# A change to a kernel

A Trainium2 kernel in Tile. Each change is traced through the code before it is run; then its result is given, and at the end why.

## The inputs

From the reference program:

~~~python
D_MODEL = 1024
BATCH = 1
SEQ = 1024
DEPTH = 1
D_MIX = D_MODEL
ATTN_HEADS = 8
ATTN_KV_HEADS = 2
ATTN_HEAD_DIM = 64
ATTN_GROUP = ATTN_HEADS // ATTN_KV_HEADS
WINDOW = 128
BLOCK = 128
N_BUCKETS = 32
MAX_DISTANCE = 128
GDN_HEADS = 4
GDN_HEAD_DIM = 128
CONV_K = 5
CHUNK = 64
N_DIR = 2
D_FF = 4 * D_MODEL
EPS = 1e-6
ATTN_Q = ATTN_HEADS * ATTN_HEAD_DIM
ATTN_KV = ATTN_KV_HEADS * ATTN_HEAD_DIM
GDN_W = GDN_HEADS * GDN_HEAD_DIM
D_IN = ATTN_Q + 2 * ATTN_KV + 4 * GDN_W + 2 * N_DIR * GDN_HEADS
SPLIT_POINTS = (ATTN_Q,
                ATTN_Q + ATTN_KV,
                ATTN_Q + 2 * ATTN_KV,
                ATTN_Q + 2 * ATTN_KV + 3 * GDN_W,
                ATTN_Q + 2 * ATTN_KV + 4 * GDN_W,
                ATTN_Q + 2 * ATTN_KV + 4 * GDN_W + N_DIR * GDN_HEADS)
kernel_name = "hymba_swa_gdn_relu2_encoder"
_drawn_inputs = setup_inputs
def setup_inputs(seed: int = 0) -> dict:
    key = jax.random.key(seed)
    ks = jax.random.split(key, 16)
    nrm = lambda k, shape, scale: jax.random.normal(k, shape, dtype=jnp.float32) * scale
    gain = lambda k, shape: 1.0 + 0.02 * jax.random.normal(k, shape, dtype=jnp.float32)
    dt = jnp.exp(jax.random.uniform(ks[7], (DEPTH, N_DIR, GDN_HEADS), minval=math.log(1e-3), maxval=math.log(1e-1)))
    return {
        "x": nrm(ks[0], (BATCH, SEQ, D_MODEL), 1.0),
        "norm_mix_w": gain(ks[1], (DEPTH, D_MODEL)),
        "w_in": nrm(ks[2], (DEPTH, D_MODEL, D_IN), D_MODEL ** -0.5),
        "rel_bias": nrm(ks[3], (N_BUCKETS, ATTN_HEADS), 0.5),
        "attn_sink": nrm(ks[4], (DEPTH, ATTN_HEADS), 1.0),
        "conv_w": nrm(ks[5], (DEPTH, CONV_K, 3 * GDN_W), CONV_K ** -0.5),
        "gdn_a_log": jnp.log(jax.random.uniform(ks[6], (DEPTH, N_DIR, GDN_HEADS), minval=1.0, maxval=16.0)),
        "gdn_dt_bias": dt + jnp.log(-jnp.expm1(-dt)),
        "gdn_norm_w": gain(ks[8], (DEPTH, GDN_HEAD_DIM)),
        "w_out": nrm(ks[9], (DEPTH, D_MIX, D_MODEL), D_MIX ** -0.5),
        "norm_ffn_w": gain(ks[10], (DEPTH, D_MODEL)),
        "w_ffn_in": nrm(ks[11], (DEPTH, D_MODEL, D_FF), D_MODEL ** -0.5),
        "w_ffn_out": nrm(ks[12], (DEPTH, D_FF, D_MODEL), D_FF ** -0.5),
        "norm_final_w": gain(ks[13], (D_MODEL,)),
    }
def setup_inputs(seed=0):
    import zlib
    import numpy as np
    out = dict(_drawn_inputs(seed))
    spreads = {}
    factors = {'norm_mix_w': 3.943,
     'attn_sink': 64.0,
     'gdn_norm_w': 6.504,
     'norm_ffn_w': 11.493,
     'norm_final_w': 20.031,
     'rel_bias': 3.047}
    for name, (base, spread) in spreads.items():
        noise = np.random.default_rng([zlib.crc32(name.encode()), seed]).standard_normal(out[name].shape)
        drawn = base * np.exp(spread * noise) if base else spread * noise
        out[name] = __import__('jax').numpy.asarray(drawn.astype(out[name].dtype))
    for name, factor in factors.items():
        out[name] = (out[name] * factor).astype(out[name].dtype)
    return out
~~~

## The kernel

This version passes the check below. Parts that the changes do not touch are left out, as marked.

~~~python
import numpy as np
import concourse.bass as bass
import concourse.tile as tile
from concourse import mybir
from concourse.masks import make_identity
F32 = mybir.dt.float32
F32R = mybir.dt.float32r
BF16 = mybir.dt.bfloat16
AF = mybir.ActivationFunctionType
ALU = mybir.AluOpType
AX = mybir.AxisListType
P = 128
SEQ = 1024
D = 1024
NT = SEQ // P
NK = D // P
HALF = 512
GH = 4
DFF = 4096
EPS = 1e-6
WINDOW = 128
NBUCKETS = 32
MAXDIST = 128
NEG = -1e30
C_AQ, C_AK, C_AV = 0, 512, 640
C_GQ, C_GK, C_GV, C_Z, C_AB = 768, 1280, 1792, 2304, 2816
PG_BUFS = 29
def bucket_onehot():
# ... lines 29 to 40 left out
    return out
def weave(*streams):
    live = [[0.0, i, g, w] for i, (g, w) in enumerate(streams)]
    while live:
        s = min(live, key=lambda e: (e[0], e[1]))
        try:
            s[0] += next(s[2]) / s[3]
        except StopIteration:
            live.remove(s)
def run(gen):
    for _ in gen:
        pass
def chain(*gens):
    for g in gens:
        yield from g
class Block:
    def __init__(self, tc, io, dbg=None):
        self.tc, self.nc, self.io = tc, tc.nc, io
        self.dbg = dbg or (lambda name, ap: None)
        self.n = 0
    def name(self, tag):
        self.n += 1
        return f"{tag}_{self.n}"
    def buf(self, tag, bufs, shape, dt=F32):
        return self.pool.tile(list(shape), dt, name=self.name(tag), tag=tag, bufs=bufs)
    def pg(self, shape=(P, SEQ), dt=F32):
        return self.buf("pg", PG_BUFS, shape, dt)
    def sc(self, shape=(P, SEQ), dt=F32):
        return self.buf("sc", 4, shape, dt)
    def wr(self, shape=(P, 4, 256), dt=F32):
        return self.buf("wr", 4, shape, dt)
    def wh(self, shape=(P, SEQ), dt=F32R):
        return self.buf("wh", 3, shape, dt)
    def wl(self, shape=(P, SEQ), dt=F32R):
        return self.buf("wl", 3, shape, dt)
    def pt(self, shape=(P, HALF), dt=F32):
        return self.buf("pt", 10, shape, dt)
    def small(self, shape, bufs=4, tag="sm"):
        return self.buf(tag, bufs, shape)
    def ps(self, tag, shape=(P, HALF)):
        return self.psum.tile(list(shape), F32, name=self.name(tag), tag=tag, bufs=4)
    def split(self, raw, h, l):
        nc = self.nc
        nc.scalar.copy(out=h, in_=raw)
        nc.gpsimd.tensor_tensor(out=l, in0=raw, in1=h.bitcast(F32), op=ALU.subtract)
    def mm3(self, ps, wh, wl, xh, xl, first, last):
        nc = self.nc
        nc.tensor.matmul(ps, wh, xh, start=first, stop=False)
        nc.tensor.matmul(ps, wh, xl, start=False, stop=False)
        nc.tensor.matmul(ps, wl, xh, start=False, stop=last)
    def setup(self):
        nc, io, c = self.nc, self.io, self.const
        t = lambda name, shape, dt=F32: c.tile(list(shape), dt, name=name)
# ... lines 94 to 112 left out
    def setup2(self):
        nc, io, c = self.nc, self.io, self.const
        t = lambda name, shape, dt=F32: c.tile(list(shape), dt, name=name)
# ... lines 116 to 119 left out
        for d, (cm, step) in enumerate(((-1, 1), (1, -1))):
# ... lines 121 to 144 left out
    def rstd(self, ss, out):
        nc = self.nc
        nc.gpsimd.tensor_scalar(out=ss, in0=ss, scalar1=1.0 / D, scalar2=EPS, op0=ALU.mult, op1=ALU.add)
        nc.gpsimd.tensor_tensor(out=out, in0=ss, in1=self.nhalf_exp[:, :1], op=ALU.pow)
    def load_x(self, t):
        x = self.pg((P, D))
        self.nc.sync.dma_start(out=x, in_=self.io["x"][0, t * P:(t + 1) * P, :])
        return x
    def norm_rows(self, x, dst=None):
        nc = self.nc
        ss, rs = self.small((P, 1)), self.small((P, 1))
        xs = dst if dst is not None else x
        scr = self.pt((P, D), BF16)
        nc.scalar.activation(out=scr, in_=x, func=AF.Square, accum_out=ss)
        self.rstd(ss, rs)
        nc.vector.tensor_scalar(out=xs, in0=x, scalar1=rs, scalar2=None, op0=ALU.mult)
        return xs
    def transpose_split(self, rows, w, pstag):
        nc = self.nc
        out = []
        for k in range(NK):
            ps = self.ps(pstag)
            for i in range(4):
                nc.tensor.transpose(ps[:, i * P:(i + 1) * P], rows[i][:, k * P:(k + 1) * P], self.ident)
            t = self.pg((P, 2, HALF), F32R)
            nc.scalar.activation(out=t[:, 0], in_=ps, func=AF.Copy, scale=w[:, k:k + 1])
            nc.vector.scalar_tensor_tensor(out=t[:, 1], in0=ps, scalar=w[:, k:k + 1], in1=t[:, 0].bitcast(F32),
                                           op0=ALU.mult, op1=ALU.subtract)
            out.append(t)
        return out
    def load_w(self, srcs):
        raws = []
        for kh in range(2):
            raw = self.wr()
            for sl, ap in srcs(kh):
                self.nc.sync.dma_start(out=raw[:, :, sl], in_=ap)
            raws.append(raw)
        return raws
    def w_cols(self, w, c0, n):
        return lambda kh: [(slice(0, n), w[kh * 512:(kh + 1) * 512, c0:c0 + n].rearrange("(k p) c -> p k c", p=P))]
    def split_w(self, raws, view):
        h, l = self.wh((P, NK, P)), self.wl((P, NK, P))
        for kh in range(2):
            self.split(view(raws[kh]), h[:, 4 * kh:4 * kh + 4, :], l[:, 4 * kh:4 * kh + 4, :])
        return h, l
    def gemm(self, ws, xs, pstag):
        ps = self.ps(pstag)
        for k in range(NK):
            self.mm3(ps, ws[0][:, k, :], ws[1][:, k, :], xs[k][:, 0], xs[k][:, 1], k == 0, k == NK - 1)
        return ps
    def pair(self, raws, order=None):
        ws = []
        for half in range(2):
            for i in range(2):
                if half == 0:
                    ws.append(self.split_w(raws, lambda r: r[:, :, i * P:(i + 1) * P]))
                yield i, half, self.gemm(ws[i], self.xt[half], "psA")
    def load_ab(self):
        raw = self.wr((P, NK, 16))
        self.nc.sync.dma_start(out=raw, in_=self.io["w_in"][0, :, C_AB:C_AB + 16].rearrange("(k p) c -> p k c", p=P))
        return raw
# ... lines 206 to 231 left out
    def gates(self, ps):
        nc = self.nc
        c = self.const
        mk = lambda name: c.tile([P, NT, 8], F32, name=name)
        tmp = lambda: self.small((P, NT, 8), bufs=6, tag="gt")
        vt = nc.vector
        bc = lambda a: a.unsqueeze(1).to_broadcast([P, NT, 8])
        u, nb = tmp(), tmp()
        vt.tensor_tensor(out=u, in0=ps[:, :, 0:8], in1=bc(self.dtb), op=ALU.add)
# ... lines 241 to 261 left out
        vt.tensor_scalar(out=g, in0=g, scalar1=-1.0, scalar2=None, op0=ALU.mult)
        self.dbg("g", g)
        self.dbg("beta", self.beta)
        gps = self.ps("psB", (P, 2, NT, 8))
        for d in range(2):
            sl = slice(4 * d, 4 * d + 4)
            nc.tensor.matmul(gps[:, 0, :, sl], self.tri[d], g[:, :, sl], start=True, stop=True)
        nc.tensor.matmul(gps[:, 1], self.ones, g, start=True, stop=True)
        gc2 = self.small((P, 2, NT, 8), bufs=1, tag="gc2")
        self.ngc, self.egc, self.negc, self.egl, self.ew = (mk(n) for n in ("ngc", "egc", "negc", "egl", "ew"))
        for r in range(2):
# ... lines 273 to 281 left out
        self.g12 = c.tile([P, P], BF16, name="g12")
        self.g3 = c.tile([64, P], BF16, name="g3")
        rr = self.sc((P, 4, P))
        r1, b1 = rr[:, 0, :], rr[:, 1, :]
        nc.scalar.copy(out=self.g12, in_=tp)
# ... lines 287 to 290 left out
        b2h = c.tile([64, P], BF16, name="b2h")
        vt.tensor_copy(out=b2h, in_=r1[0:64, :])
        vt.tensor_copy(out=b2b, in_=b2h)
        vt.tensor_tensor(out=self.g3, in0=r1[0:64, :], in1=b2b, op=ALU.subtract)
        self.cc, self.w2 = mk("cc"), mk("w2")
        self.dbg("ngc", self.ngc)
        self.dbg("egl", self.egl)
    def conv_silu(self, ct, raw, out):
        nc = self.nc
        acc = self.sc((P, SEQ))
        w = self.conv[:, ct, :]
        nc.vector.tensor_scalar(out=acc, in0=raw[:, 2:2 + SEQ], scalar1=w[:, 2:3], scalar2=None, op0=ALU.mult)
        for j in (0, 1, 3, 4):
            nc.vector.scalar_tensor_tensor(out=acc, in0=raw[:, j:j + SEQ], scalar=w[:, j:j + 1], in1=acc,
                                           op0=ALU.mult, op1=ALU.add)
        nc.scalar.activation(out=out, in_=acc, func=AF.Silu)
    def proj_conv(self, c0, kind, raws=None):
        nc = self.nc
        for p in range(2):
            if raws is None:
                raws = self.load_w(self.w_cols(self.io["w_in"][0], c0 + 256 * p, 256))
            bufs = []
            for i, half, ps in self.pair(raws):
                if half == 0:
                    raw = self.sc((P, SEQ + 4))
                    nc.gpsimd.memset(raw[:, 0:2], 0.0)
                    nc.gpsimd.memset(raw[:, SEQ + 2:SEQ + 4], 0.0)
                    bufs.append(raw)
                raw = bufs[i]
                nc.scalar.copy(out=raw[:, 2 + half * HALF:2 + (half + 1) * HALF], in_=ps)
                yield
                if half == 1:
                    h = 2 * p + i
                    ct = {"q": 0, "k": 4, "v": 8}[kind] + h
                    out = self.sc() if kind == "v" else self.pg()
                    self.conv_silu(ct, raw, out)
                    getattr(self, "head_" + kind)(h, out)
            raws = None
    def transposed(self, src, half, tag="psB"):
        nc = self.nc
        ps = self.ps(tag, (P, 4, P))
        for i in range(4):
            o = half * HALF + i * P
            nc.tensor.transpose(ps[:, i, :], src[:, o:o + P], self.ident)
        return ps
    def sumsq(self, ps, dst):
        scr = self.small((P, P), bufs=2, tag="scr")
        for i in range(4):
            self.nc.scalar.activation(out=scr, in_=ps[:, i, :], func=AF.Square, accum_out=dst[:, i:i + 1])
    def head_k(self, h, out):
        nc = self.nc
        self.kT[h] = out
        for half in range(2):
            ps = self.transposed(out, half)
            self.sumsq(ps, self.ssk[:, h, 4 * half:4 * half + 4])
            kt = self.pt((P, 4, P))
            nc.vector.tensor_copy(out=kt, in_=ps)
            nc.sync.dma_start(out=self.kvd[4 * half:4 * half + 4, :, 0, h, :].rearrange("c t d -> t c d"), in_=kt)
# ... lines 349 to 356 left out
    def head_q(self, h, out):
        self.qT[h] = out
        for half in range(2):
            ps = self.transposed(out, half)
            self.sumsq(ps, self.ssq[:, h, 4 * half:4 * half + 4])
    def head_v(self, h, out):
        nc = self.nc
        for half in range(2):
            ps = self.transposed(out, half)
            v = self.pt((P, 4, P))
            sl = slice(4 * half, 4 * half + 4)
            nc.vector.tensor_tensor(out=v, in0=ps, in1=self.irk[:, h, sl].unsqueeze(2).to_broadcast([P, 4, P]), op=ALU.mult)
            nc.sync.dma_start(out=self.kvd[sl, :, 1, h, :].rearrange("c t d -> t c d"), in_=v)
    def proj_z(self):
        nc = self.nc
        for p in range(2):
            raws = self.load_w(self.w_cols(self.io["w_in"][0], C_Z + 256 * p, 256))
            for i, half, ps in self.pair(raws):
                z = self.pt()
                nc.scalar.activation(out=z, in_=ps, func=AF.Silu)
                nc.sync.dma_start(out=self.zd[2 * p + i, :, half * HALF:(half + 1) * HALF], in_=z)
                yield 5.2
    def proj_attn(self):
        nc = self.nc
        w = self.io["w_in"][0]
        raws = self.load_w(self.w_cols(w, C_AK, 256))
        lo, up = slice(0, 64), slice(64, 128)
        self.kh, self.kl = [self.pg(dt=F32R) for _ in range(2)], self.pg(dt=F32R)
        self.va = self.pg((P, NT, P))
        for i, half, ps in self.pair(raws):
            tok = slice(half * HALF, (half + 1) * HALF)
            t = self.pt()
            nc.vector.tensor_copy(out=t, in_=ps)
            if i == 0:
                swap = self.pt()
                nc.sync.dma_start(out=swap[up, :], in_=t[lo, :])
                nc.sync.dma_start(out=swap[lo, :], in_=t[up, :])
                for v, (r, o) in enumerate(((lo, up), (up, lo))):
                    nc.scalar.copy(out=self.kh[v][r, tok], in_=t[r, :])
                    nc.scalar.copy(out=self.kh[v][o, tok], in_=swap[o, :])
                    nc.gpsimd.tensor_tensor(out=self.kl[r, tok], in0=t[r, :], in1=self.kh[v][r, tok].bitcast(F32),
                                            op=ALU.subtract)
            else:
                pv = self.transposed(t, 0)
                nc.vector.tensor_copy(out=self.va[:, 4 * half:4 * half + 4, :], in_=pv)
            yield 5.2
        for p in range(2):
            def srcs(kh):
                rows = w[kh * 512:(kh + 1) * 512]
                return [(slice(kv * P, (kv + 1) * P),
                         rows[:, kv * 256 + p * P:kv * 256 + (p + 1) * P].rearrange("(k p) c -> p k c", p=P))
                        for kv in range(2)]
            raws = self.load_w(srcs)
            ws = []
            for half in range(2):
                for i in range(2):
                    if half == 0:
                        h, l = self.wh((P, NK, 2, 64)), self.wl((P, NK, 2, 64))
                        for kh in range(2):
                            rv = raws[kh].rearrange("p k (v c) -> p k v c", v=2)
                            ks = slice(4 * kh, 4 * kh + 4)
                            for v in range(2):
                                self.split(rv[:, :, v, i * 64:(i + 1) * 64], h[:, ks, v, :], l[:, ks, v, :])
                        ws.append([x.rearrange("p k v c -> p k (v c)") for x in (h, l)])
                    ps = self.gemm(ws[i], self.xt[half], "psA")
                    q = self.pt()
                    nc.vector.tensor_scalar(out=q, in0=ps, scalar1=0.125, scalar2=None, op0=ALU.mult)
                    nc.sync.dma_start(out=self.qad[:, :, 2 * p + i, half * HALF:(half + 1) * HALF].rearrange("v c t -> (v c) t"),
                                      in_=q)
                    yield 5.2
    def bias_rows(self):
        nc = self.nc
        rb = self.small((NBUCKETS + 1, 8), bufs=1, tag="rb")
        nc.gpsimd.memset(rb[NBUCKETS:NBUCKETS + 1, :], 1.0)
        nc.sync.dma_start(out=rb[0:NBUCKETS, :], in_=self.io["rel_bias"])
        oh = self.pt((NBUCKETS + 1, 512))
        nc.sync.dma_start(out=oh, in_=self.io["onehot"])
        ps = self.ps("psB")
        nc.tensor.matmul(ps[:8, :], rb, oh, start=True, stop=True)
        row = self.pt((8, 512))
        nc.vector.tensor_copy(out=row, in_=ps[:8, :])
        nc.sync.dma_start(out=self.biasd, in_=row.unsqueeze(1).to_broadcast([8, P, 512]))
    def bias_table(self):
        self.bias = []
        for b in range(4):
            t = self.pg((P, 2, 3 * P))
            src = bass.AP(tensor=self.biasd.tensor, offset=self.biasd.offset + 2 * b * P * 512 + P - 1,
                          ap=[[511, P], [P * 512, 2], [1, 3 * P]])
            self.nc.sync.dma_start(out=t, in_=src)
            self.bias.append(t)
    def attn_scores(self, n, kv, mx, q):
        nc = self.nc
        lo, hi = max(n - 1, 0), min(n + 2, NT)
        width, boff = (hi - lo) * P, (lo - (n - 1)) * P
        rows = slice(64 * kv, 64 * kv + 64)
        tiles = []
        for gp in range(2):
            s = self.wr((P, 2, 3 * P))
            for i in range(2):
                g = 2 * gp + i
                head = 4 * kv + g
                ps = self.ps("psA")
                keys = slice(lo * P, hi * P)
                nc.tensor.matmul(ps[:, :width], q[:, g, :], self.kh[kv][:, keys], start=True, stop=False)
                nc.tensor.matmul(ps[:, :width], q[rows, g, :], self.kl[rows, keys], start=False, stop=True)
                nc.vector.tensor_tensor_reduce(out=s[:, i, :width], in0=ps[:, :width],
                                               in1=self.bias[head // 2][:, head % 2, boff:boff + width],
                                               op0=ALU.add, op1=ALU.max, scale=1.0, scalar=-3e38,
                                               accum_out=mx[:, g:g + 1])
            tiles.append(s)
        nm, es, sm = (self.small((P, 4), tag="nm", bufs=8) for _ in range(3))
        ns = self.nsink[:, 4 * kv:4 * kv + 4]
        nc.vector.scalar_tensor_tensor(out=nm, in0=mx, scalar=-1.0, in1=ns, op0=ALU.mult, op1=ALU.min)
        nc.vector.tensor_tensor(out=es, in0=nm, in1=ns, op=ALU.subtract)
# ... lines 471 to 476 left out
        for g in range(4):
            s = tiles[g // 2][:, g % 2, :width]
            nc.vector.tensor_scalar(out=s, in0=s, scalar1=sm[:, g:g + 1], scalar2=None, op0=ALU.mult)
        return tiles, list(range(lo, hi))
    def attn_transpose(self, tiles, kbs):
        nc = self.nc
        out = []
        for j in range(len(kbs)):
            ps = self.ps("psA", (P, 4, P))
            for g in range(4):
                nc.tensor.transpose(ps[:, g, :], tiles[g // 2][:, g % 2, j * P:(j + 1) * P], self.ident)
            pt = self.pt((P, 4, P))
            nc.scalar.copy(out=pt, in_=ps)
            out.append(pt)
        return out
    def attn_value(self, n, pts, kbs):
        nc = self.nc
        ps = self.ps("psA")
        for j, kb in enumerate(kbs):
            for kv in range(2):
                nc.tensor.matmul(ps[64 * kv:64 * kv + 64, :], self.va[:, kb, 64 * kv:64 * kv + 64],
                                 pts[kv][j].rearrange("p g q -> p (g q)"), start=j == 0, stop=j == len(kbs) - 1)
        o = self.pt()
        nc.vector.tensor_copy(out=o, in_=ps)
        nc.sync.dma_start(out=self.mad[n], in_=o)
    def attention(self):
        prev = None
        mx = lambda: self.small((P, 4), tag="nm", bufs=8)
        def query(n, kv):
            nc = self.nc
            both = (self.wl if kv else self.wh)((P, 2, 4, P), F32)
            raw, q = both[:, 0], both[:, 1].bitcast(F32R)
            for r in (slice(0, 64), slice(64, 128)):
                nc.sync.dma_start(out=raw[r], in_=self.qad[kv, :, :, n * P:(n + 1) * P])
            o = slice(64 - 64 * kv, 128 - 64 * kv)
            nc.scalar.copy(out=q, in_=raw)
            nc.gpsimd.tensor_tensor(out=q[o], in0=raw[o], in1=q[o].bitcast(F32), op=ALU.subtract)
            return q
        for n in range(NT):
            t0, kbs = self.attn_scores(n, 0, mx(), query(n, 0))
            yield 1.3
            if prev:
                p1 = self.attn_transpose(*prev[1])
                yield 1.3
                self.attn_value(prev[0], [prev[2], p1], prev[1][1])
                yield 2.6
            t1, _ = self.attn_scores(n, 1, mx(), query(n, 1))
            yield 1.3
            p0 = self.attn_transpose(t0, kbs)
            yield 1.3
            prev = (n, (t1, kbs), p0)
        p1 = self.attn_transpose(*prev[1])
        yield 1.3
        self.attn_value(prev[0], [prev[2], p1], prev[1][1])
        yield 2.6
    def prep(self):
        nc = self.nc
        self.diag = [self.sc((P, 32, 32)) for _ in range(2)]
        for c in range(NT):
            sl = slice(c * P, (c + 1) * P)
            gg, kq = self.ps("psB", (P, GH, P)), self.ps("psB", (P, GH, P))
            for h in range(GH):
                nc.tensor.matmul(gg[:, h, :], self.kT[h][:, sl], self.kT[h][:, sl], start=True, stop=True)
            for h in range(GH):
                nc.tensor.matmul(kq[:, h, :], self.kT[h][:, sl], self.qT[h][:, sl], start=True, stop=True)
            for d in range(2):
                dec, at = self.pt((P, GH, P)), self.pt((P, GH, P))
                rows = self.ps("psB", (P, GH, P))
                for h in range(GH):
                    i = 8 * c + 4 * d + h
                    nc.tensor.matmul(rows[:, h, :], self.selb[:, i:i + 1].to_broadcast([P, P]), self.g12,
                                     start=True, stop=False)
                    nc.tensor.matmul(rows[:, h, :], self.selb[0:64, i:i + 1].to_broadcast([64, P]), self.g3,
                                     start=False, stop=False)
                    nc.tensor.matmul(rows[:, h, :], self.identb, self.maskb[d], start=False, stop=True)
                for h in range(GH):
                    i = 4 * d + h
                    nc.scalar.activation(out=dec[:, h, :], in_=rows[:, h, :], func=AF.Exp,
                                         bias=self.ngc[:, c, i:i + 1])
                for h in range(GH):
                    i = 4 * d + h
                    nc.vector.scalar_tensor_tensor(out=at[:, h, :], in0=dec[:, h, :],
                                                   scalar=self.cc[:, c, i:i + 1], in1=gg[:, h, :],
                                                   op0=ALU.mult, op1=ALU.mult)
                for q in range(4):
                    r = slice(32 * q, 32 * q + 32)
                    nc.scalar.copy(out=self.diag[d][r, :, 4 * c:4 * c + 4].rearrange("p i h -> p h i"),
                                   in_=at[r, :, r])
                nc.sync.dma_start(out=self.atd[c, :, d], in_=at)
                nc.vector.tensor_tensor(out=dec, in0=dec, in1=kq, op=ALU.mult)
                nc.sync.dma_start(out=self.pd[c, :, d], in_=dec)
                yield 1.5
    def eliminate(self, d):
        nc = self.nc
        m = self.sc((P, 32, 32))
        nc.vector.transpose(out=m.rearrange("p a b -> p (a b)"), in_=self.diag[d].rearrange("p a b -> p (a b)"))
        t = self.sc((P, 32, 32))
        tf = t.rearrange("p a b -> p (a b)")
        nc.gpsimd.memset(tf, 0.0)
        nc.gpsimd.memset(tf[:, 0:1024:33], 1.0)
        elim = self.pt((P, HALF))
        yield 1.1
        for k in (range(31) if d == 0 else range(31, 0, -1)):
            rr, xx = (slice(k + 1, 32), slice(0, k + 1)) if d == 0 else (slice(0, k), slice(k, 32))
            nr, nx = rr.stop - rr.start, xx.stop - xx.start
            tmp = elim[:, :nr * nx].rearrange("p (a b) -> p a b", a=nr)
            nc.vector.tensor_tensor(out=tmp, in0=m[:, rr, k:k + 1].to_broadcast([P, nr, nx]),
                                    in1=t[:, k:k + 1, xx].to_broadcast([P, nr, nx]), op=ALU.mult)
            nc.vector.tensor_tensor(out=t[:, rr, xx], in0=t[:, rr, xx], in1=tmp, op=ALU.subtract)
            yield 0.55
        self.tdiag[d] = t
    def invert(self, tt):
        nc = self.nc
        blk = lambda q: slice(32 * q, 32 * q + 32)
        ct, ctt = [], []
        for d in range(2):
            a, b = self.pg((P, 32, 32)), self.pg((P, 32, 32))
            nc.vector.transpose(out=b.rearrange("p a b -> p (a b)"), in_=self.tdiag[d].rearrange("p a b -> p (a b)"))
            nc.vector.transpose(out=a, in_=self.tdiag[d].rearrange("p i x -> p x i"))
            ct.append(a)
            ctt.append(b)
        pairs = (((0, 1), (2, 3)), ((1, 0), (3, 2)))
        sub = ((0, 1), (3, 2))
# ... lines 600 to 602 left out
        for i in range(4):
            ns = slice(8 * i, 8 * i + 8)
            at = []
            for d in range(2):
                a = self.pg((P, 2, GH, P))
                nc.sync.dma_start(out=a, in_=self.atd[2 * i:2 * i + 2, :, d].rearrange("c p h x -> p c h x"))
                at.append(flat(a))
                tt[d][i] = self.pg((P, 2, GH, P)) if d else (self.wl if i % 2 else self.wh)((P, 2, GH, P), F32)
                nc.gpsimd.memset(tt[d][i].rearrange("p c h x -> p (c h x)"), 0.0)
            t = [flat(tt[d][i]) for d in range(2)]
            for d in range(2):
                for q in range(4):
                    nc.scalar.copy(out=t[d][blk(q), :, blk(q)], in_=ctt[d][blk(q), :, ns].rearrange("p x n -> p n x"))
            px = self.ps("psB", (P, 8, 32))
            for n in range(8):
                for j in range(2):
                    for d in range(2):
                        s, e = pairs[d][j]
                        nc.tensor.matmul(px[blk(e), n, :], at[d][blk(s), n, blk(e)], ct[d][blk(s), :, 8 * i + n],
                                         start=True, stop=True)
            x32 = self.pg((P, 8, 32))
            nc.scalar.copy(out=x32, in_=px)
            yield 1.4
            pyt, py = self.ps("psB", (P, 8, 32)), self.ps("psB", (P, 8, 32))
            for n in range(8):
                for j in range(2):
                    for d in range(2):
                        s, e = pairs[d][j]
                        nc.tensor.matmul(pyt[blk(s), n, :], x32[blk(e), n, :], ctt[d][blk(e), :, 8 * i + n],
                                         start=True, stop=True)
                for d in range(2):
                    e = sub[d][1]
                    nc.tensor.matmul(py[blk(e), n, :], ctt[d][blk(e), :, 8 * i + n], x32[blk(e), n, :],
                                     start=True, stop=True)
            t64 = self.pg((P, 8, 64))
            for d in range(2):
                for s, e in pairs[d]:
                    nc.vector.tensor_scalar(out=t[d][blk(s), :, blk(e)], in0=pyt[blk(s)], scalar1=-1.0, scalar2=None,
                                            op0=ALU.mult)
                a, b = sub[d]
                for q in (a, b):
                    c = slice(32 * (q % 2), 32 * (q % 2) + 32)
                    nc.scalar.copy(out=t64[blk(q), :, c], in_=ct[d][blk(q), :, ns].rearrange("p x n -> p n x"))
                nc.gpsimd.memset(t64[blk(a), :, 32 * (b % 2):32 * (b % 2) + 32], 0.0)
                nc.vector.tensor_scalar(out=t64[blk(b), :, 32 * (a % 2):32 * (a % 2) + 32], in0=py[blk(b)], scalar1=-1.0,
                                        scalar2=None, op0=ALU.mult)
            yield 2.4
            px = self.ps("psB", (P, 8, 64))
            for d in range(2):
                s, e = ends[d]
                for n in range(8):
                    nc.tensor.matmul(px[e, n, :], at[d][s, n, e], t64[s, n, :], start=True, stop=True)
            xs = self.pg((P, 8, 64))
            nc.scalar.copy(out=xs, in_=px)
            yield 1.8
            py = self.ps("psB", (P, 8, 64))
            for d in range(2):
                s, e = ends[d]
                for n in range(8):
                    nc.tensor.matmul(py[s, n, :], xs[e, n, :], t[d][e, n, e], start=True, stop=True)
            for d in range(2):
                s, e = ends[d]
                nc.vector.tensor_scalar(out=t[d][s, :, e], in0=py[s], scalar1=-1.0, scalar2=None, op0=ALU.mult)
            yield 1.8
    def scan(self, d, tt):
        nc = self.nc
        order = range(NT) if d == 0 else range(NT - 1, -1, -1)
        state = None
        tag = "psB"
        for step, c in enumerate(order):
            sl = slice(c * P, (c + 1) * P)
            last = step == NT - 1
            ta, tb = self.sc((P, 2, GH, P)), self.sc((P, 2, GH, P))
            k, r = ta[:, 0], ta[:, 1]
            if last:
                nc.sync.dma_start(out=r, in_=self.kvd[c, :, 1])
            else:
                nc.sync.dma_start(out=ta, in_=self.kvd[c])
            pmat = self.pg((P, GH, P))
            nc.sync.dma_start(out=pmat, in_=self.pd[c, :, d])
            if state is not None:
                ps = self.ps(tag, (P, GH, P))
                for h in range(GH):
                    nc.tensor.matmul(ps[:, h, :], self.kT[h][:, sl], state[:, h, :], start=True, stop=True)
                for h in range(GH):
                    i = 4 * d + h
                    nc.vector.scalar_tensor_tensor(out=r[:, h, :], in0=ps[:, h, :], scalar=self.negc[:, c, i:i + 1],
                                                   in1=r[:, h, :], op0=ALU.mult, op1=ALU.add)
            px = self.ps(tag, (P, GH, P))
            for h in range(GH):
                nc.tensor.matmul(px[:, h, :], tt[c // 2][:, c % 2, h, :], r[:, h, :], start=True, stop=True)
            col = lambda a: a[:, c, 4 * d:4 * d + 4].unsqueeze(2).to_broadcast([P, GH, P])
            if not last:
                nc.vector.tensor_tensor(out=tb[:, 1], in0=px, in1=col(self.w2), op=ALU.mult)
            nc.vector.tensor_tensor(out=tb[:, 0], in0=px, in1=col(self.cc), op=ALU.mult)
            yield 2.2
            if not last:
                ps = self.ps(tag, (P, GH, P))
# ... lines 701 to 703 left out
                for h in range(GH):
                    i = 4 * d + h
                    if state is None:
                        nc.vector.tensor_copy(out=new[:, h, :], in_=ps[:, h, :])
                    else:
                        nc.vector.scalar_tensor_tensor(out=new[:, h, :], in0=state[:, h, :],
                                                       scalar=self.egl[:, c, i:i + 1], in1=ps[:, h, :],
                                                       op0=ALU.mult, op1=ALU.add)
            if d == 0 and c % 2 == 0:
                self.o[c // 2] = self.pg((P, 2, GH, P))
            o = self.o[c // 2][:, c % 2]
            po = self.ps(tag, (P, GH, P))
            for h in range(GH):
                nc.tensor.matmul(po[:, h, :], pmat[:, h, :], tb[:, 0, h, :], start=True, stop=True)
            if d == 0 and state is None:
                nc.vector.tensor_copy(out=o, in_=po)
            else:
                if state is not None:
                    pq = self.ps(tag, (P, GH, P))
                    for h in range(GH):
                        nc.tensor.matmul(pq[:, h, :], self.qT[h][:, sl], state[:, h, :], start=True, stop=True)
                    for h in range(GH):
                        i = 4 * d + h
                        if d == 0:
                            nc.scalar.activation(out=o[:, h, :], in_=pq[:, h, :], func=AF.Copy,
                                                 scale=self.egc[:, c, i:i + 1])
                        else:
                            nc.vector.scalar_tensor_tensor(out=o[:, h, :], in0=pq[:, h, :],
                                                           scalar=self.egc[:, c, i:i + 1], in1=o[:, h, :],
                                                           op0=ALU.mult, op1=ALU.add)
                nc.vector.tensor_tensor(out=o, in0=o, in1=po, op=ALU.add)
            if not last:
                state = new
            yield 2.6
    def load_wout(self, part):
        nc = self.nc
        w = self.io["w_out"][0]
        out = self.wo[part]
        for k in range(4 * part, 4 * part + 4):
            raw = self.wr((P, D))
            if k < 4:
                for kv in range(2):
                    r = (4 * kv + k) * 64
                    nc.sync.dma_start(out=raw[64 * kv:64 * kv + 64, :], in_=w[r:r + 64, :])
            else:
                nc.sync.dma_start(out=raw, in_=w[k * P:(k + 1) * P, :])
            h, l = (self.wh(), self.wl()) if k < 3 else (self.pg(dt=F32R), self.pg(dt=F32R))
            self.split(raw, h, l)
            out.append((h, l))
            yield 0.1
    def out_gemm(self, h, mh, ml, wo):
        nc = self.nc
        for nh in range(2):
            sl = slice(nh * HALF, (nh + 1) * HALF)
            ps = self.ps("psA")
            for k in range(4):
                self.mm3(ps, mh[:, k, :], ml[:, k, :], wo[k][0][:, sl], wo[k][1][:, sl], k == 0, k == 3)
            nc.vector.tensor_tensor(out=h[:, sl], in0=h[:, sl], in1=ps, op=ALU.add)
            yield 2.6
    def out_attn(self, order):
        while len(self.wo[0]) < 4:
            yield 0.5
        for c in order:
            mix = self.wr((P, 4, P))
            self.nc.sync.dma_start(out=mix, in_=self.mad[c].rearrange("p (g q) -> p g q", g=4))
            self.dbg(f"mixa{c}", mix)
            mh, ml = self.pt((P, 4, P), F32R), self.pt((P, 4, P), F32R)
            self.split(mix, mh, ml)
            self.h[c] = self.load_x(c)
            yield from self.out_gemm(self.h[c], mh, ml, self.wo[0])
    def out_gdn(self, c):
        nc = self.nc
        mix, zc = self.wr((P, GH, P)), self.wr((P, 2, GH, P))
        nc.sync.dma_start(out=zc[:, 0], in_=self.zd[:, :, c * P:(c + 1) * P].rearrange("h p t -> p h t"))
        o = self.o[c // 2][:, c % 2]
        so, f = self.small((P, GH)), self.small((P, GH))
        scr = self.small((P, P), bufs=2, tag="scr")
        for h in range(GH):
            nc.scalar.activation(out=scr, in_=o[:, h, :], func=AF.Square, accum_out=so[:, h:h + 1])
        s2 = self.sq2[:, :, c]
        nc.vector.tensor_tensor(out=so, in0=so, in1=s2, op=ALU.mult)
        nc.vector.tensor_scalar(out=so, in0=so, scalar1=1.0 / P, scalar2=EPS, op0=ALU.mult, op1=ALU.add)
        nc.vector.reciprocal(out=so, in_=so)
        nc.vector.tensor_tensor(out=so, in0=so, in1=s2, op=ALU.mult)
        nc.gpsimd.tensor_tensor(out=f, in0=so, in1=self.half_exp[:, 0:4], op=ALU.pow)
        nc.vector.tensor_tensor(out=zc[:, 1], in0=o, in1=f.unsqueeze(2).to_broadcast([P, GH, P]), op=ALU.mult)
        ps = self.ps("psB", (P, GH, P))
        for h in range(GH):
            nc.tensor.transpose(ps[:, h, :], zc[:, 1, h, :], self.ident)
        nc.vector.scalar_tensor_tensor(out=mix, in0=ps, scalar=self.w_gdn, in1=zc[:, 0], op0=ALU.mult, op1=ALU.mult)
        self.dbg(f"mixg{c}", mix)
        m = self.pg((P, 2, GH, P), F32R)
        self.split(mix, m[:, 0], m[:, 1])
        return m[:, 0], m[:, 1]
    def hn_half(self, half):
        rows = [self.norm_rows(self.h[4 * half + i], self.sc((P, D))) for i in range(4)]
        return self.transpose_split(rows, self.w_ffn, "psA")
    def load_w1(self, g):
        raws = self.load_w(self.w_cols(self.io["w_ffn_in"][0], 256 * g, 256))
        return [self.split_w(raws, lambda r: r[:, :, i * P:(i + 1) * P]) for i in range(2)]
    def load_w2(self, g):
        out = []
        for i in range(2):
            raw = self.wr((P, D))
            r = (2 * g + i) * P
            self.nc.sync.dma_start(out=raw, in_=self.io["w_ffn_out"][0, r:r + P, :])
            h, l = self.sc(dt=F32R), self.sc(dt=F32R)
            for half in range(2):
                sl = slice(half * HALF, (half + 1) * HALF)
                self.split(raw[:, sl], h[:, sl], l[:, sl])
            out.append((h, l))
        return out
    def ffn1(self, w1, first=False):
        nc = self.nc
        out = [[None, None], [None, None]]
        order = [(i, half) for half in (1, 0) for i in range(2)] if first else [(i, half) for i in range(2) for half in (1, 0)]
        for i, half in order:
            a = self.pg((P, 2, HALF), F32R)
            ps = self.gemm(w1[i], self.hnt[half], "psA")
            r, q = self.pt(), self.pt()
            nc.scalar.activation(out=r, in_=ps, func=AF.Relu)
            nc.vector.scalar_tensor_tensor(out=q, in0=ps, scalar=0.0, in1=r, op0=ALU.max, op1=ALU.mult)
            nc.scalar.copy(out=a[:, 0], in_=q)
            nc.gpsimd.tensor_tensor(out=a[:, 1], in0=q, in1=a[:, 0].bitcast(F32), op=ALU.subtract)
            out[i][half] = a
        return out
    def ffn2(self, a, w2, tiles, last):
        nc = self.nc
# ... lines 832 to 842 left out
    def finish(self, t):
        nc = self.nc
        ss, rs = self.small((P, 1)), self.small((P, 1))
        scr = self.pt((P, D), BF16)
        nc.scalar.activation(out=scr, in_=self.h[t], func=AF.Square, accum_out=ss)
        self.rstd(ss, rs)
        o = self.wr((P, D))
        nc.vector.scalar_tensor_tensor(out=o, in0=self.h[t], scalar=rs, in1=self.w_fin, op0=ALU.mult, op1=ALU.mult)
        nc.sync.dma_start(out=self.io["out"][0, t * P:(t + 1) * P, :], in_=o)
    def build(self):
        tc, nc = self.tc, self.nc
        with (
            tc.tile_pool(name="const", bufs=1) as self.const,
            tc.tile_pool(name="pool", bufs=1) as self.pool,
            tc.tile_pool(name="psum", bufs=1, space=bass.MemoryType.PSUM) as self.psum,
            tc.tile_pool(name="dram", bufs=1, space=bass.MemoryType.DRAM) as dram,
        ):
            d = lambda name, shape: dram.tile(list(shape), F32, name=name)
            self.biasd = d("biasd", (8, P, 512))[:]
            self.zd, self.mad = d("zd", (GH, P, SEQ))[:], d("mad", (NT, P, HALF))[:]
            self.qad = d("qad", (2, 64, 4, SEQ))[:]
            self.kvd = d("kvd", (NT, P, 2, GH, P))[:]
            self.pd, self.atd = d("pd", (NT, P, 2, GH, P))[:], d("atd", (NT, P, 2, GH, P))[:]
            self.phases()
    def phases(self):
        nc = self.nc
        w = self.io["w_in"][0]
        self.setup()
        xs = [self.load_x(t) for t in range(4)]
        raw_ab = self.load_ab()
        raw_k = self.load_w(self.w_cols(w, C_GK, 256))
        xs += [self.load_x(t) for t in range(4, NT)]
        self.setup2()
        self.kT, self.qT, self.o, self.h = ([None] * NT for _ in range(4))
        self.xt = []
        ab, k = self.proj_ab(raw_ab), self.proj_conv(C_GK, "k", raw_k)
        for half in range(2):
            rows = [self.norm_rows(xs[4 * half + i]) for i in range(4)]
            self.xt.append(self.transpose_split(rows, self.w_mix, "psA"))
            next(ab)
            if half == 0:
                next(k), next(k)
        run(ab)
        run(k)
        run(self.proj_conv(C_GV, "v"))
        run(self.proj_conv(C_GQ, "q"))
        self.sq2 = self.const.tile([P, GH, NT], F32, name="sq2")
        nc.vector.tensor_scalar(out=self.sq2, in0=self.ssq, scalar1=EPS, scalar2=float(P), op0=ALU.add, op1=ALU.mult)
        nc.vector.reciprocal(out=self.sq2, in_=self.sq2)
        self.tdiag = [None, None]
        self.bias_rows()
        weave((chain(self.proj_z(), self.proj_attn()), 104.0),
              (chain(self.prep(), self.eliminate(0), self.eliminate(1)), 75.0))
        self.bias_table()
        tt = [[None] * 4, [None] * 4]
        self.wo = [[], []]
        back = range(NT - 1, -1, -1)
        weave((chain(self.attention(), self.out_attn(back)), 117.0),
              (chain(self.invert(tt), self.scan(0, tt[0]), self.load_wout(0), self.scan(1, tt[1]), self.load_wout(1)), 95.0))
        self.hnt = [None, None]
        for c in back:
            mh, ml = self.out_gdn(c)
            run(self.out_gemm(self.h[c], mh, ml, self.wo[1]))
            self.dbg(f"h{c}", self.h[c])
            if c == 2:
                self.hnt[1] = self.hn_half(1)
                w1 = self.load_w1(0)
        self.hnt[0] = self.hn_half(0)
        ng = DFF // 256
        a = self.ffn1(w1, True)
        w1, w2 = self.load_w1(1), self.load_w2(0)
        for g in range(ng):
            if g + 1 < ng:
                nxt = self.ffn1(w1)
                if g + 2 < ng:
                    w1 = self.load_w1(g + 2)
                else:
                    self.w_fin = self.wh((P, D), F32)
                    nc.sync.dma_start(out=self.w_fin, in_=self.io["norm_final_w"].unsqueeze(0).to_broadcast([P, D]))
            self.ffn2(a, w2, (7, 6, 5, 4, 3, 2, 1, 0), g == ng - 1)
            if g + 1 < ng:
                a, w2 = nxt, self.load_w2(g + 1)
_INS = ["x", "norm_mix_w", "w_in", "rel_bias", "attn_sink", "conv_w", "gdn_a_log", "gdn_dt_bias", "gdn_norm_w", "w_out",
        "norm_ffn_w", "w_ffn_in", "w_ffn_out", "norm_final_w"]
def kernel(**inputs):
    import concourse.bacc as bacc
    from concourse.bass_utils import run_bass_kernel_spmd
    nc = bacc.Bacc("TRN2", target_bir_lowering=False, num_devices=1)
    arrays = {f"in_{n}": np.ascontiguousarray(inputs[n]) for n in _INS}
    arrays["in_onehot"] = bucket_onehot()
    io = {n[3:]: nc.dram_tensor(n, a.shape, mybir.dt.from_np(a.dtype), kind="ExternalInput").ap()
          for n, a in arrays.items()}
    io["out"] = nc.dram_tensor("out", (1, SEQ, D), F32, kind="ExternalOutput").ap()
    with tile.TileContext(nc, schedule_with_timeline_sim=True) as tc:
        Block(tc, io).build()
    r = run_bass_kernel_spmd(nc, [arrays], core_ids=[0])
    return r.results[0]["out"]
~~~

## The check

Each version is built for the chip and then run in the instruction-level simulator with its race detector on. The run must end, and the outputs must be finite and agree with the reference within bounds. A version can fail by a data race, a semaphore race, a deadlock, NaN or inf, wrong values, a read of memory that it has not written, or a refusal by the build. The simulator fills memory that was never written with NaN and refuses most reads of bytes that still belong to an earlier tile. Tile gives a tile its slot at its first write; tiles of one tag take their slots in the order in which the code first writes them, while other ready work may be reordered; a deadlock over slots is found when the kernel is built.

## Change 1, to the kernel above

~~~diff
--- before.py
+++ after.py
@@ -303,7 +303,9 @@
         for j in (0, 1, 3, 4):
             nc.vector.scalar_tensor_tensor(out=acc, in0=raw[:, j:j + SEQ], scalar=w[:, j:j + 1], in1=acc,
                                            op0=ALU.mult, op1=ALU.add)
+        out = acc if out is None else out
         nc.scalar.activation(out=out, in_=acc, func=AF.Silu)
+        return out
     def proj_conv(self, c0, kind, raws=None):
         nc = self.nc
         for p in range(2):
@@ -318,12 +320,12 @@
                     bufs.append(raw)
                 raw = bufs[i]
                 nc.scalar.copy(out=raw[:, 2 + half * HALF:2 + (half + 1) * HALF], in_=ps)
-                yield
+                yield 5.2
                 if half == 1:
                     h = 2 * p + i
                     ct = {"q": 0, "k": 4, "v": 8}[kind] + h
-                    out = self.sc() if kind == "v" else self.pg()
-                    self.conv_silu(ct, raw, out)
+                    out = None if kind == "v" else self.pg()
+                    out = self.conv_silu(ct, raw, out)
                     getattr(self, "head_" + kind)(h, out)
             raws = None
     def transposed(self, src, half, tag="psB"):
@@ -504,7 +506,7 @@
         mx = lambda: self.small((P, 4), tag="nm", bufs=8)
         def query(n, kv):
             nc = self.nc
-            both = (self.wl if kv else self.wh)((P, 2, 4, P), F32)
+            both = self.pg((P, 2, 4, P))
             raw, q = both[:, 0], both[:, 1].bitcast(F32R)
             for r in (slice(0, 64), slice(64, 128)):
                 nc.sync.dma_start(out=raw[r], in_=self.qad[kv, :, :, n * P:(n + 1) * P])
@@ -531,7 +533,7 @@
         yield 2.6
     def prep(self):
         nc = self.nc
-        self.diag = [self.sc((P, 32, 32)) for _ in range(2)]
+        self.diag = [self.pg((P, 32, 32)) for _ in range(2)]
         for c in range(NT):
             sl = slice(c * P, (c + 1) * P)
             gg, kq = self.ps("psB", (P, GH, P)), self.ps("psB", (P, GH, P))
@@ -620,7 +622,7 @@
                         s, e = pairs[d][j]
                         nc.tensor.matmul(px[blk(e), n, :], at[d][blk(s), n, blk(e)], ct[d][blk(s), :, 8 * i + n],
                                          start=True, stop=True)
-            x32 = self.pg((P, 8, 32))
+            x32 = self.pt((P, 8, 32))
             nc.scalar.copy(out=x32, in_=px)
             yield 1.4
             pyt, py = self.ps("psB", (P, 8, 32)), self.ps("psB", (P, 8, 32))
@@ -634,7 +636,7 @@
                     e = sub[d][1]
                     nc.tensor.matmul(py[blk(e), n, :], ctt[d][blk(e), :, 8 * i + n], x32[blk(e), n, :],
                                      start=True, stop=True)
-            t64 = self.pg((P, 8, 64))
+            t64 = self.pt((P, 8, 64))
             for d in range(2):
                 for s, e in pairs[d]:
                     nc.vector.tensor_scalar(out=t[d][blk(s), :, blk(e)], in0=pyt[blk(s)], scalar1=-1.0, scalar2=None,
@@ -652,7 +654,7 @@
                 s, e = ends[d]
                 for n in range(8):
                     nc.tensor.matmul(px[e, n, :], at[d][s, n, e], t64[s, n, :], start=True, stop=True)
-            xs = self.pg((P, 8, 64))
+            xs = self.pt((P, 8, 64))
             nc.scalar.copy(out=xs, in_=px)
             yield 1.8
             py = self.ps("psB", (P, 8, 64))
@@ -664,12 +666,14 @@
                 s, e = ends[d]
                 nc.vector.tensor_scalar(out=t[d][s, :, e], in0=py[s], scalar1=-1.0, scalar2=None, op0=ALU.mult)
             yield 1.8
-    def scan(self, d, tt):
+    def scan(self, d, tt, between={}):
         nc = self.nc
         order = range(NT) if d == 0 else range(NT - 1, -1, -1)
         state = None
         tag = "psB"
         for step, c in enumerate(order):
+            if step in between:
+                yield from between[step]
             sl = slice(c * P, (c + 1) * P)
             last = step == NT - 1
             ta, tb = self.sc((P, 2, GH, P)), self.sc((P, 2, GH, P))
@@ -678,7 +682,7 @@
                 nc.sync.dma_start(out=r, in_=self.kvd[c, :, 1])
             else:
                 nc.sync.dma_start(out=ta, in_=self.kvd[c])
-            pmat = self.pg((P, GH, P))
+            pmat = self.pt((P, GH, P))
             nc.sync.dma_start(out=pmat, in_=self.pd[c, :, d])
             if state is not None:
                 ps = self.ps(tag, (P, GH, P))
@@ -735,11 +739,10 @@
             if not last:
                 state = new
             yield 2.6
-    def load_wout(self, part):
+    def load_wout(self, part, ks=range(4)):
         nc = self.nc
         w = self.io["w_out"][0]
-        out = self.wo[part]
-        for k in range(4 * part, 4 * part + 4):
+        for k in (4 * part + i for i in ks):
             raw = self.wr((P, D))
             if k < 4:
                 for kv in range(2):
@@ -749,7 +752,7 @@
                 nc.sync.dma_start(out=raw, in_=w[k * P:(k + 1) * P, :])
             h, l = (self.wh(), self.wl()) if k < 3 else (self.pg(dt=F32R), self.pg(dt=F32R))
             self.split(raw, h, l)
-            out.append((h, l))
+            self.wo[part][k % 4] = (h, l)
             yield 0.1
     def out_gemm(self, h, mh, ml, wo):
         nc = self.nc
@@ -760,10 +763,10 @@
                 self.mm3(ps, mh[:, k, :], ml[:, k, :], wo[k][0][:, sl], wo[k][1][:, sl], k == 0, k == 3)
             nc.vector.tensor_tensor(out=h[:, sl], in0=h[:, sl], in1=ps, op=ALU.add)
             yield 2.6
-    def out_attn(self, order):
+    def out_attn(self):
         while len(self.wo[0]) < 4:
             yield 0.5
-        for c in order:
+        for c in range(NT - 1, -1, -1):
             mix = self.wr((P, 4, P))
             self.nc.sync.dma_start(out=mix, in_=self.mad[c].rearrange("p (g q) -> p g q", g=4))
             self.dbg(f"mixa{c}", mix)
@@ -792,9 +795,19 @@
             nc.tensor.transpose(ps[:, h, :], zc[:, 1, h, :], self.ident)
         nc.vector.scalar_tensor_tensor(out=mix, in0=ps, scalar=self.w_gdn, in1=zc[:, 0], op0=ALU.mult, op1=ALU.mult)
         self.dbg(f"mixg{c}", mix)
-        m = self.pg((P, 2, GH, P), F32R)
-        self.split(mix, m[:, 0], m[:, 1])
-        return m[:, 0], m[:, 1]
+        mh, ml = self.pt((P, GH, P), F32R), self.pt((P, GH, P), F32R)
+        self.split(mix, mh, ml)
+        return mh, ml
+    def out_all(self):
+        while len(self.wo[1]) < 4:
+            yield 0.5
+        for c in range(NT - 1, -1, -1):
+            mh, ml = self.out_gdn(c)
+            yield from self.out_gemm(self.h[c], mh, ml, self.wo[1])
+            self.dbg(f"h{c}", self.h[c])
+            if c == 2:
+                self.hnt[1] = self.hn_half(1)
+                self.w1 = self.load_w1(0)
     def hn_half(self, half):
         rows = [self.norm_rows(self.h[4 * half + i], self.sc((P, D))) for i in range(4)]
         return self.transpose_split(rows, self.w_ffn, "psA")
@@ -884,29 +897,23 @@
                 next(k), next(k)
         run(ab)
         run(k)
-        run(self.proj_conv(C_GV, "v"))
         run(self.proj_conv(C_GQ, "q"))
         self.sq2 = self.const.tile([P, GH, NT], F32, name="sq2")
         nc.vector.tensor_scalar(out=self.sq2, in0=self.ssq, scalar1=EPS, scalar2=float(P), op0=ALU.add, op1=ALU.mult)
         nc.vector.reciprocal(out=self.sq2, in_=self.sq2)
         self.tdiag = [None, None]
         self.bias_rows()
-        weave((chain(self.proj_z(), self.proj_attn()), 104.0),
-              (chain(self.prep(), self.eliminate(0), self.eliminate(1)), 75.0))
+        weave((chain(self.proj_conv(C_GV, "v"), self.proj_z(), self.proj_attn()), 145.0),
+              (chain(self.prep(), self.eliminate(0), self.eliminate(1)), 110.0))
         self.bias_table()
         tt = [[None] * 4, [None] * 4]
-        self.wo = [[], []]
-        back = range(NT - 1, -1, -1)
-        weave((chain(self.attention(), self.out_attn(back)), 117.0),
-              (chain(self.invert(tt), self.scan(0, tt[0]), self.load_wout(0), self.scan(1, tt[1]), self.load_wout(1)), 95.0))
+        self.wo = [{}, {}]
         self.hnt = [None, None]
-        for c in back:
-            mh, ml = self.out_gdn(c)
-            run(self.out_gemm(self.h[c], mh, ml, self.wo[1]))
-            self.dbg(f"h{c}", self.h[c])
-            if c == 2:
-                self.hnt[1] = self.hn_half(1)
-                w1 = self.load_w1(0)
+        self.scanned = set()
+        weave((chain(self.attention(), self.out_attn(), self.out_all()), 150.0),
+              (chain(self.invert(tt), self.load_wout(0, (0, 3)), self.scan(0, tt[0], {5: self.load_wout(0, (1,))}),
+                     self.load_wout(0, (2,)), self.scan(1, tt[1]), self.load_wout(1)), 95.0))
+        w1 = self.w1
         self.hnt[0] = self.hn_half(0)
         ng = DFF // 256
         a = self.ffn1(w1, True)
~~~

### Trace

1. The diff, hunk by hunk.
- `conv_silu`: `out` may be None, then Silu runs in place on `acc` (tag sc), and `out` is returned.
- `proj_conv`: `yield 5.2`; V passes None, K and Q still pass a pg tile.
- `query`: `both` moves from wh/wl to pg.
- `prep`: the two `diag` tiles move from sc to pg.
- `invert`: `x32`, `t64`, `xs` move from pg to pt.
- `scan`: `between` runs a generator before a step; `pmat` moves from pg to pt.
- `load_wout`: takes `ks`, stores at `self.wo[part][k % 4]`.
- `out_attn`: own order. `out_gdn`: split result in two pt tiles. `out_all`: new generator holding the old loop.
- `phases`: V joins the first weave; wout loads are spread; `out_all` joins the second weave.

2. In-place Silu. `nc.scalar.activation(out=out, in_=acc, ...)` with `out = acc` reads and writes the same elements in one instruction, with identical patterns. The Trainium skill's warning on partly overlapping operands concerns VectorE's 2-port modes; this is a ScalarE instruction with exact overlap. The five VectorE taps write `acc` before it, and `head_v` reads the returned tile. Value unchanged.

3. V moved after Q. `head_v` reads `self.irk`, whose writer is not printed (part of `head_k` is left out). V already followed only K before the change, and K is still finished by `run(k)`. `head_v` writes `kvd[..., 1, h, :]`; the readers are in `scan`, in the second weave, after all of V is traced. `prep` reads kT, qT and the gates, not V. No read moved ahead of its writer.

4. `yield 5.2`: does every consumer take it? `weave` divides the value, so a bare yield would have failed there; `run` and `next(k)` drop it. Consistent.

5. Slots of sc in the first weave (4). A call of stream A costs 5.2/145 = 0.03586. V calls: 1 raw0, 2 raw1, 3 gemm, 4 acc0, 5 acc1 and then raw0', 6 raw1', 7 gemm, 8 acc0', 9 acc1'. Call 8 starts at 0.2510. Stream B: prep takes 16 × 1.5/110 = 0.2182; then `eliminate(0)` makes `m` and `t`, then k=0 at 0.2282, and one k per 0.005. Before call 8, k = 0..4 are traced.
 First pair: raw0, raw1, acc0, then acc1 with raw0 gone. At most 4, since `diag` left sc.
 Second pair: raw0', raw1', m, t are live when acc0' is first written. That is a fifth tile. Can it ever get a slot?

6. Following that question. raw0' and raw1' are freed only by convolutions, the first of which needs acc0'. `t` is kept as `tdiag[0]`. `m` is freed after k=30, traced after acc0'. What do k=5..30 need? They read and write only `m`, `t` and `elim`; `elim` was first written at k=0, before call 8. They take no new sc, pt or PSUM tile and depend on nothing in V. They are ready work and may be placed before the blocked acc0', so `m` is released, acc0' takes its slot, raw0' is freed, and acc1' (with raw1', t) fits. The next sc writes, `m` and `t` of `eliminate(1)`, come at 0.383, after acc1'. No cycle. The final FFN loop has a similar form: h 8, hnt 16, a 4 and nxt 4 make 32 pg tiles against 29, with the freeing `ffn2` later in code.

7. pg in the first weave (29): xt 16, kT 4, qT 4, diag 2 = 26. `proj_attn` adds kh 2, kl 1, va 1. It starts at 83.2/145 = 0.574; both diag tiles have their last read in the opening transpose of `eliminate`, at 0.218 and 0.383. So 28 at that point. `m` of `eliminate(1)` waits on sc tiles only, not on kh.

8. pg during `invert`: kT, qT 8, kh, kl, va 4, bias 4, ct and ctt 4, tt[1] up to 4, at 2, `both` 1 = 27. The wh and wl rings hold tt[0][0], tt[0][2] and tt[0][1], tt[0][3], leaving one slot each, which query no longer uses.

9. wh and wl. `load_wout(0, (0, 3))`: k=0 takes the third slot of each; k=3 takes two pg. Step 5 of `scan(0)` loads k=1: it needs tt[0][0] (c 0,1) and tt[0][1] (c 2,3), last read at steps 1 and 3. k=2 after the scan needs tt[0][2] (c 4,5) and tt[0][3] (c 6,7), both finished. Every slot is free in code order.

10. wr against attention. B reaches the first wout load at 29.6/95 = 0.312; attention lasts to 62.4/150 = 0.416, so they overlap now. Worst point: t1 of the previous n (2) and t0 (2) fill the ring, then `raw`. It waits for `attn_transpose` of the previous t1, which needs psA and pt, not wr or pg. The next score tiles wait for `raw`, freed by `split` into wh/wl or pg, which have room. After `scores(n, 1)` the same holds with t0 and p0. A `both` queued behind k=3's pg pair waits on the same transposes. Closed.

11. pg in `scan(0)` beside attention: 16 + tt[1] 4 + wo 2 + o 2 + state + `both` 1. `new` is set in left-out lines; taking pg with 2 live gives 27. During `scan(1)`, on the same assumption: kT, qT 8, tt[1] 4, wo 2, o 4, state 2, h up to 8 = 28. After it, wo[1] 8, o 4, h 8, wo 2 = 22. At c == 2: h 8, wo[1] 8, o[0] 1, hnt[1] 8 = 25.

12. pt (10): attention holds p0 3 and p1 3, `invert` at most 3, so 9; then `attn_value` frees 6 before the next three. `pmat` adds one or two. `mh`, `ml` live for one out_gemm. All tiles moved to pt are at most 2 KiB, and the ones moved to pg are 4 KiB, so no slot grows.

13. The gates on dictionaries. `self.wo[0]` gains keys 0, 3, 1, 2; `len < 4` holds `out_attn` until the fourth. `self.wo[1]` receives (4..7) % 4 = 0..3, after `scan(1)`, so every `o` is traced before `out_gdn` reads it. `wo[k]` indexes correctly. Polling advances A's clock, so B always runs on. `self.hnt` is set before the weave and `self.w1` is read after it. `hn_half(1)` runs at c == 2, when h[4..7] are final; `load_w1` finds wh free since `out_attn` precedes `out_all`.

14. Operands and PSUM. GpSimd still touches only SBUF (`raw`, `q`, `mix`, `t64`). PSUM tags and accumulation flags are untouched; V's transposes use psB beside prep's gg, kq and rows, which is three plus one of four slots.

15. Weighing. No printed line gives a wrong value or an unordered access. The riskiest new access is the first write of acc0' with raw0', raw1', m and t live. It is closed by the elimination loop, whose `tmp = elim[:, :nr * nx]` needs no new tile, so `m` is freed independently. The remaining risk is the scheduler's handling of that wait and the unseen tag of `new`. The forecast is a pass.

Verdict before the run: it passes the check (chance of passing: 83 in 100).

### Result

The version passed the check.

## Why change 1 passed

A near version deadlocked:

~~~text
DeadlockException: Deadlock detected!
Tile wr_677_4428 (needed by I-4429, InstDMACopy from kernel.py::749) is waiting for a slot of tag 'wr' of pool 'pool' (bufs=4); all of that tag's slots are held by wr_650_4323, wr_653_4332, wr_671_4414, wr_674_4421.
Tile wh_675_4424 (needed by I-4426, InstTensorCopy from kernel.py::84) is waiting for a slot of tag 'wh' of pool 'pool' (bufs=3); all of that tag's slots are held by wh_537_3709, wh_669_4410, wh_672_4417.
Tile wl_673_4418 (needed by I-4420, InstTensorTensor from kernel.py::85) is waiting for a slot of tag 'wl' of pool 'pool' (bufs=3); all of that tag's slots are held by wl_470_3354, wl_602_4054, wl_670_4411.
[cut]
~~~

From that version to this one:

~~~diff
--- before.py
+++ after.py
@@ -667,5 +667,5 @@
                 nc.vector.tensor_scalar(out=t[d][s, :, e], in0=py[s], scalar1=-1.0, scalar2=None, op0=ALU.mult)
             yield 1.8
-    def scan(self, d, tt):
+    def scan(self, d, tt, between={}):
         nc = self.nc
         order = range(NT) if d == 0 else range(NT - 1, -1, -1)
@@ -673,4 +673,6 @@
         tag = "psB"
         for step, c in enumerate(order):
+            if step in between:
+                yield from between[step]
             sl = slice(c * P, (c + 1) * P)
             last = step == NT - 1
@@ -738,9 +740,8 @@
                 state = new
             yield 2.6
-    def load_wout(self, part):
+    def load_wout(self, part, ks=range(4)):
         nc = self.nc
         w = self.io["w_out"][0]
-        out = self.wo[part]
-        for k in range(4 * part, 4 * part + 4):
+        for k in (4 * part + i for i in ks):
             raw = self.wr((P, D))
             if k < 4:
@@ -752,5 +753,5 @@
             h, l = (self.wh(), self.wl()) if k < 3 else (self.pg(dt=F32R), self.pg(dt=F32R))
             self.split(raw, h, l)
-            out.append((h, l))
+            self.wo[part][k % 4] = (h, l)
             yield 0.1
     def out_gemm(self, h, mh, ml, wo):
@@ -907,9 +908,10 @@
         self.bias_table()
         tt = [[None] * 4, [None] * 4]
-        self.wo = [[], []]
+        self.wo = [{}, {}]
         self.hnt = [None, None]
         self.scanned = set()
         weave((chain(self.attention(), self.out_attn(), self.out_all()), 150.0),
-              (chain(self.invert(tt), self.load_wout(0), self.scan(0, tt[0]), self.scan(1, tt[1]), self.load_wout(1)), 95.0))
+              (chain(self.invert(tt), self.load_wout(0, (0, 3)), self.scan(0, tt[0], {5: self.load_wout(0, (1,))}),
+                     self.load_wout(0, (2,)), self.scan(1, tt[1]), self.load_wout(1)), 95.0))
         w1 = self.w1
         self.hnt[0] = self.hn_half(0)
~~~

The easiest place to break was the `w_out` load moved ahead of `scan(0)`. `invert` leaves `tt[0][0]`, `tt[0][2]` in `wh` and `tt[0][1]`, `tt[0][3]` in `wl`, so each 3-slot ring has one slot free.

Of `wh` and `wl`, `self.load_wout(0, (0, 3))` takes only that slot (k=0); k=3 takes a pg pair. `{5: self.load_wout(0, (1,))}` follows the last reads of `tt[0][0]` (step 1) and `tt[0][1]` (step 3), and k=2 follows the scan.

The near version ran `load_wout(0)` whole before the scan. Its message shows the raws of k=1 and k=2, likely `wr_671` and `wr_674`, stuck: `wl_673` waits behind `wl_470`, `wl_602`, `wl_670`, and `wh_675` behind `wh_537`, `wh_669`, `wh_672`. With two more `wr` slots held, k=3's raw `wr_677` gets none. Likely the pg pair of k=3 then stays unwritten, and the scan's later pg tiles, such as `self.o[c // 2]`, queue behind it, so the scan stalls before it can release `tt[0][1]`. By the numbering, `wh_672` is k=1's high part and already holds a slot, so `tt[0][0]` had been released: the scan had got part of the way. The message is cut before any pg line.

The deciding rule is the task's and the message's: tiles of one tag are first written in code order, and a full ring waits for a release.

On a chip. No chip run of this version is shown, and a pass in the simulator leaves that open.

The trace in hindsight. The forecast was right. Step 9 decided it: one free slot in each of `wh` and `wl`, k=1 after steps 1 and 3, k=2 after the scan. It did not spell out how k=3's pg pair could hold back the scan. Step 15 put the main risk at acc0' instead, while the near version's run shows the `w_out` placement was the sensitive one. Recounted and correct: 0.2510 for call 8, 83.2/145, 29.6/95, 62.4/150, and pg totals 28 (step 7), 27 (step 8), 22 and 25. Step 6 rested on an assumed reordering and step 11 on the unprinted tag of `new`; the pass settles both doubts for the build. Step 3 rested on the unprinted writer of `self.irk`.

To carry over. When a load is moved ahead of the phase that frees its ring, count the free slots of every tag it takes, and check whether its blocked tiles stand in front of tiles of another tag which that phase needs to make progress.
